# A change to a kernel

A Trainium2 kernel in raw Bass. Each change is traced through the code before it is run; then its result is given, and at the end why.

## The inputs

From the reference program:

~~~python
D_MODEL = 1024
BATCH = 1
SEQ = 256
DEPTH = 2
CHUNK = 64
Q_BLOCK = 128
NORM_EPS = 1e-6
MAX_STREAM_OFFSET = 4096
GDN_HEADS = 8
GDN_DK = 128
GDN_DV = 128
CONV_WIDTH = 4
GDN_QKV = 2 * GDN_HEADS * GDN_DK + GDN_HEADS * GDN_DV
GDN_Z = GDN_HEADS * GDN_DV
MLA_HEADS = 8
MLA_Q_LORA = 384
MLA_KV_LORA = 256
MLA_NOPE = 128
MLA_ROPE = 64
MLA_V = 128
MLA_QK_DIM = MLA_NOPE + MLA_ROPE
ROPE_BASE = 10000.0
D_FF = 4 * D_MODEL
N_BRANCHES = 2
PROJ_SIZES = (GDN_QKV, GDN_Z, GDN_HEADS, GDN_HEADS, MLA_Q_LORA, MLA_KV_LORA, MLA_ROPE, N_BRANCHES * D_MODEL)
PROJ_WIDTH = GDN_QKV + GDN_Z + 2 * GDN_HEADS + MLA_Q_LORA + MLA_KV_LORA + MLA_ROPE + N_BRANCHES * D_MODEL
kernel_name = "hybrid_gdn_mla_sandwich_trunk"
~~~

The reference program's inputs, by name, type and shape:

~~~text
x: float32 [1, 256, 1024]
positions: int32 [1, 256]
w_in: float32 [2, 1024, 6864]
conv_w: float32 [2, 4, 3072]
A_log: float32 [2, 8]
dt_bias: float32 [2, 8]
gdn_norm_w: float32 [2, 128]
q_a_norm_w: float32 [2, 384]
w_uq: float32 [2, 384, 1536]
kv_a_norm_w: float32 [2, 256]
w_ukv: float32 [2, 256, 2048]
w_branch_a: float32 [2, 1024, 1024]
w_branch_b: float32 [2, 1024, 1024]
w_out: float32 [2, 1024, 1024]
pre_mix_norm_w: float32 [2, 1024]
post_mix_norm_w: float32 [2, 1024]
pre_ffn_norm_w: float32 [2, 1024]
post_ffn_norm_w: float32 [2, 1024]
w_ff1: float32 [2, 1024, 4096]
w_ff2: float32 [2, 4096, 1024]
~~~

## The kernel

This version passes the check below. Parts that the changes do not touch are left out, as marked.

~~~python
from contextlib import ExitStack
import math
import numpy as np
import concourse.bass as bass
from concourse import mybir
F32 = mybir.dt.float32
F32R = mybir.dt.float32r
I32 = mybir.dt.int32
ALU = mybir.AluOpType
ACT = mybir.ActivationFunctionType
AX = mybir.AxisListType.X
P = 128
DEPTH, D, S = 2, 1024, 256
KD = D // P
NT = S // P
H, DK = 8, 128
ROPE, QL, KVL = 64, 384, 256
# ... lines 18 to 26 left out
QUAD = 32
PAIRS = [0, 2, 1, 3]
KK_BANK = [0, 1, 2, 0]
KS_BANK = [4, 3]
QK_BANK = [1, 3, 0, 2]
SIZES = [2, 4, 8, 16]
PRE_MIX, POST_MIX, PRE_FFN, POST_FFN, CONV = 0, KD, 2 * KD, 3 * KD, 4 * KD
QA = CONV + 4 * (QKV // P)
KVA = QA + KQ
GDN = KVA + KKV
# ... lines 37 to 43 stand in the diff
    jobs, n = [], 0
    for kind, numbers, pieces in (("lat", range(3), 2), ("k", range(1), 2), ("z", range(1), 2), ("k", range(1, 4), 2),
                                  ("z", range(1, 4), 2), ("v", range(2), 2), ("gate", range(1), 2), ("v", range(2, 4), 2),
                                  ("q", range(4), 2),
                                  ("kn", range(4), 0.5), ("vt", range(4), 0.5), ("uq", (4, 5, 0, 1, 2, 3), 1),
                                  ("gate", range(1, 8), 2), ("ya", range(4), 2), ("yb", range(4), 2),
                                  ("out", range(4), 2), ("ff1", range(16), 2), ("ff2", range(4), 8)):
        for i in numbers:
            jobs.append((kind, i, list(range(int(n), max(int(n) + 1, int(n + pieces))))))
            n += pieces
    return jobs, int(n)
JOBS, NPIECE = jobs_of_a_layer()
JOB = {(kind, i): j for j, (kind, i, _) in enumerate(JOBS)}
EVAC_BY_ACT = {"v", "q", "k", "uq", "kn", "vt", "z", "gate"}
NJOB = len(JOBS)
NACT_EVAC = sum(k in EVAC_BY_ACT for k, _, _ in JOBS)
NDVE_EVAC = NJOB - NACT_EVAC
def steps_through(n, job=False):
    if job:
        return sum(len(p) for _, _, p in JOBS[:n + 1])
    if n < 0:
        return n + 1
    return sum(len([q for q in p if q <= n]) for _, _, p in JOBS)
NSTEP = steps_through(NJOB - 1, job=True)
def evacs_through(j):
    mine = JOBS[j][0] in EVAC_BY_ACT
    return mine, sum((k in EVAC_BY_ACT) == mine for k, _, _ in JOBS[:j + 1])
def schedule():
    o = [("xsplit", 0), ("xsplit", 1), ("sq", 0), ("sq", 1), ("sqsum", 0), ("sq", 2), ("sq", 3), ("sqsum", 1)]
    late = []
    def job(kind, i, after=None):
        o.append(("job", JOB[kind, i]))
# ... lines 76 to 78 left out
    def half(kind, i):
        o.append(("half", JOB[kind, i]))
# ... lines 81 to 83 left out
    job("lat", 0)
    job("lat", 1)
    o += [("norm", 0), ("latn", 0)]
    job("lat", 2)
    half("k", 0)
    o.append(("latm", 0))
    job("k", 0)
    o += [("logits", 0), ("latl", 0), ("latn", 1), ("logits", 1)]
    half("z", 0)
    o += [("logits", 2), ("latm", 1), ("conv", 0)]
# ... lines 94 to 96 left out
    o.append(("gc", 0))
# ... lines 98 to 104 left out
    o += [("silu", 0), ("ksq", 0), ("silu", 1), ("ksq", 1), ("trig", 0)]
    job("k", 3)
    o += [("silu", 2), ("ksq", 2), ("conv", 3)]
    half("z", 1)
    o += [("ksum", 0), ("ksum", 1), ("ksc", 0), ("silu", 3), ("ksq", 3)]
    job("z", 1)
    o += [("kk", 0), ("kk", 1), ("ksum", 2), ("ksum", 3), ("ksc", 1), ("ksr", 0)]
    half("z", 2)
    o += [("kk", 2), ("kk", 3), ("x1", 0)]
# ... lines 114 to 118 left out
    behind = {n: [] for n in range(len(between) + 3)}
    for n in range(8):
        behind[2 * n + 2].append(("conv", 4 + n))
        behind[2 * n + 3].append(("silu", 4 + n))
    behind[0] += [("zsilu", i) for i in range(4)]
    for n, at_ in enumerate((7, 9, 10, 13)):
        behind[at_].insert(0, ("vtrans", n))
    for n, at_ in enumerate((1, 3)):
        behind[at_].insert(0, ("ktrans", n))
    steps = [[(step, lv)] for lv in range(len(SIZES)) for step in ("lvP", "lvV")]
    steps += [[(step, 0)] for step in ("pairP", "pairV", "lastP", "lastV")]
    steps += [[(step, 0), (step, 1)] for step in ("t_v0", "t_st", "t_ks", "t_v1")]
    for n, (kind, part, i) in enumerate(between):
        if n == 4:
            half("gate", 0)
        o.extend(steps[n])
        if n == 4:
            job("gate", 0)
# ... lines 137 to 143 stand in the diff
    o += behind[17]
    job("kn", 3)
    o += [("q2", 1), ("q2", 2), ("q2", 3), ("lnexp", 1), ("t_o", 0)]
    job("vt", 0)
    o += [("qk", 2), ("qk", 3), ("qd", 1)]
    job("vt", 1)
    job("vt", 2)
    o.append(("t_o", 1))
    job("vt", 3)
    o.append(("osq", 0))
    for n, i in enumerate((4, 5, 0, 1, 2, 3)):
        job("uq", i)
        if i >= 4:
            late.append(("qrope", i - 4))
        if 1 <= n <= 4:
            o.append(("onrm", n - 1))
        if n < 3:
            o.append(("osq", n + 1))
    o += [("exptanh", 0), ("sc", 0), ("osplit", 0), ("osplit", 1)]
    for n in range(6):
        job("gate", 1 + n)
        if n:
            o.append(("pv", n - 1))
        else:
            o.append(("sc", 1))
        o.append(("tr", n))
        if n + 2 < 6:
            o.append(("sc", n + 2))
# ... lines 172 to 174 left out
    o += [("pv", 5), ("lnexp", 2)]
# ... lines 176 to 184 left out
    o += [("ysum", 0), ("post", 0), ("fsplit_x", 0)]
    for i in range(16):
        o.append(("job", JOB["ff1", i]))
        if i == 0:
            o.append(("squares", 1))
        if i == 1:
            o.append(("norm", 1))
# ... lines 192 to 198 left out
    o += [("ysum", 1), ("post", 1)]
# ... lines 200 to 202 left out
def build(nc, x_in, pos_in, w_in, prm_in, cst_in, out):
    with ExitStack() as ctx:
# ... lines 205 to 219 left out
        cst = keep("cst", [P, NCST])
        prm_all = keep("prm_all", [P, DEPTH, NPRM])
        cosT = keep("cosT", [P, S])
        sinT = keep("sinT", [P, S])
        sq = [keep(f"sq{i}", [P, 512]) for i in range(2)]
# ... lines 225 to 254 left out
        krx = ph("krx", [P, S], 124)
        kra = ph("kra", [P, S], 125)
        rl = [ph(f"rl{i}", [P, S], 126 + i) for i in range(2)]
        krb = ph("krb", [64, S], 123)
        q2 = ph("q2", [P, H, S], 32)
# ... lines 260 to 263 left out
        qr = ph("qr", [P, 4, S], 107)
# ... lines 265 to 284 left out
        E = [ph(f"E{i}", [P, 512], 60 + 2 * i) for i in range(2)]
# ... lines 286 to 298 left out
        fr = [ph(f"fr{i}", [P, 512], 80 + 2 * i) for i in range(4)]
        pos_i = ph("pos_i", [P, S], 40, I32)
        ang = ph("ang", [P, 5, S], 41)
        dense = [psum(f"dense{i}") for i in range(3)]
        sides = ctx.enter_context(nc.psum_tensor("sides", [P, 5, 512], F32))
        side = [sides[:, i, :] for i in range(5)]
        k_squares = [sq[0], sq[1], rn[0], rn[1]]
        ident = cst[:, C_ID:C_ID + P]
        upto = cst[:, C_UT:C_UT + P]
        future = cst[:, C_NEG:C_NEG + P]
# ... lines 309 to 315 stand in the diff
        def along(ap, w):
            return ap.rearrange("p (n a) -> p n a", a=1).broadcast_to([P, ap.shape[1], w])
        def broadcast_gate(h, t):
            half, e = divmod(h, 4)
            c0 = e % 2 * S + t * P
            return sides[:, 2 * half + e // 2, c0:c0 + P]
        def broadcast_gates(half, t):
            return sides[:, 2 * half:2 * half + 2, :].rearrange("p b (e t c) -> p b e t c", e=2, t=NT)[:, :, :, t, :]
        def beta_places(ap):
            return ap.rearrange("p (t n) -> p t n", t=NT)[:, :, 8:16]
# ... lines 326 to 334 left out
        act_evac, dve_evac = S_("act_evac"), S_("dve_evac")
        rises_per_layer = {}
        def signal(name, rises):
            s = S_(name)
            rises_per_layer[s.name] = rises
            return s
        fu_hi, fu_lo = (signal("fu_hi", 8), signal("fu_lo", 8))
        x_hi, x_lo = (signal("x_hi", 8), signal("x_lo", 8))
        sq_sum_dve, sq_sum_pool = (signal("sq_sum_dve", 3), signal("sq_sum_pool", 2))
        x_by_pool, x_by_dve, y_add = (signal("x_by_pool", 4), signal("x_by_dve", 4), signal("y_add", 4))
        squared, sumsq, rnorm, x_mean = (signal("squared", 8), signal("sumsq", 2), signal("rnorm", 4), signal("x_mean", 1))
        pre_scaled, u_hi, u_lo = (signal("pre_scaled", 4), signal("u_hi", 4), signal("u_lo", 4))
        ab_mm, ab_z, ab_abs = (signal("ab_mm", 1), signal("ab_z", 2), signal("ab_abs", 1))
        ab_ex, ab_w, ab_ln, ab_rc = (signal("ab_ex", 1), signal("ab_w", 2), signal("ab_ln", 1), signal("ab_rc", 1))
        ab_sp, ab_a, ab_g, gc_mm = (signal("ab_sp", 3), signal("ab_a", 2), signal("ab_g", 1), signal("gc_mm", 1))
        gc_copied, gc_exp, conv_mid, silu_done = (signal("gc_copied", 4), signal("gc_exp", 2), signal("conv_mid", 72), signal("silu_done", 12))
        tap0, dt_mm, dt_arg, q_sq = (signal("tap0", 12), signal("dt_mm", 2), signal("dt_arg", 4), signal("q_sq", 4))
        vtrans_mm, vtrans_out, ks_sq, ks_mm = (signal("vtrans_mm", 4), signal("vtrans_out", 4), signal("ks_sq", 4), signal("ks_mm", 4))
        ks_eps, ks_inv, ks_beta, ks_ln, ks_root = (signal("ks_eps", 2), signal("ks_inv", 2), signal("ks_beta", 2), signal("ks_ln", 1),
# ... lines 354 to 360 stand in the diff
        x1_copied, x1_mask, x1_xt, x1_x = (signal("x1_copied", 4), signal("x1_mask", 1), signal("x1_xt", 1), signal("x1_x", 1))
        lv_p, lv_p_out, lv_v, lv_x, lv_xt = (signal("lv_p", 4), signal("lv_p_out", 4), signal("lv_v", 4), signal("lv_x", 4),
                                             signal("lv_xt", 4))
        zero_turn, xt_zeroed, w_zeroed, xt_diag, w_diag = (signal("zero_turn", 4), signal("xt_zeroed", 3), signal("w_zeroed", 1), signal("xt_diag", 4), signal("w_diag", 2))
        pair_p, pair_p_out, pair_v, pair_xt, pair_x = (signal("pair_p", 1), signal("pair_p_out", 1), signal("pair_v", 1),
                                                       signal("pair_xt", 2), signal("pair_x", 1))
        last_p, last_p_out, last_v, last_xt = (signal("last_p", 2), signal("last_p_out", 2), signal("last_v", 2), signal("last_xt", 2))
        t_v0m, t_v0o, t_stm, t_sto = (signal("t_v0m", 2), signal("t_v0o", 2), signal("t_stm", 2), signal("t_sto", 2))
# ... lines 369 to 375 stand in the diff
        pv_hi, pv_lo, h_sum = (signal("pv_hi", 6), signal("pv_lo", 6), signal("h_sum", 4))
        h_hi, h_lo, y_sq, y_mm = (signal("h_hi", 4), signal("h_lo", 4), signal("y_sq", 8), signal("y_mm", 2))
        y_r, y_scaled, f_sq = (signal("y_r", 4), signal("y_scaled", 8), signal("f_sq", 16))
        f_hi, f_lo = (signal("f_hi", 16), signal("f_lo", 16))
        block = ctx.enter_context(nc.Block())
        def due(l, s, n):
            return l * rises_per_layer[s.name] + n
        def products_done(l, j):
            return l * NSTEP + steps_through(j, job=True) + RING
        def unit(n):
            return (0, range(4 * n, 4 * n + 4)) if n < 2 else (1, range(2 * (n - 2), 2 * (n - 2) + 2))
        def conv_place(n):
            return [kT, vT, qT][n // 4], [H, 2 * H, 0][n // 4] + 2 * (n % 4)
        def conv_job(n):
            return JOB["kvq"[n // 4], n % 4]
        def heads_of(g):
            return range(4 * (g % 2), 4 * (g % 2) + 4)
        def piece_width(n):
            kind = next(k for k, _, p in JOBS if n in p)
            return KQ * 256 if kind == "uq" else PIECE
        def splits_wanted(l, what, n):
# ... lines 397 to 401 left out
            return l * NPIECE + {("xsplit", 1): 1 + l, ("sq", 0): 2 + l, ("sqsum", 1): 3 + l}.get((what, n), 0)
# ... lines 403 to 412 left out
        def _(sp):
# ... lines 414 to 429 left out
        def _(pe):
            mm = nc.tensor.matmul
            pe.sem_inc(steps_done, RING)
            def banks_free(l, j):
                if j >= 3:
                    by_act, n = evacs_through(j - 3)
                    if by_act:
                        pe.wait_ge(act_evac, l * NACT_EVAC + n)
                    else:
                        pe.wait_ge(dve_evac, l * NDVE_EVAC + n)
# ... lines 440 to 457 left out
            def half(l, j):
                def need(k):
                    if j == JOB["k", 0] and k % 2 == 0:
# ... lines 461 to 465 left out
            def job(l, j):
# ... lines 467 to 471 left out
                if kind in ("v", "q", "k", "z", "gate", "lat"):
                    a_, b_ = (xh, xl) if kind == "lat" else (uh, ul)
                    def need(k):
                        if kind == "lat" and i == 0:
# ... lines 476 to 484 left out
                elif kind in ("ya", "yb", "out"):
# ... lines 486 to 488 left out
                    def need(k):
                        if kind == "ya" and i == 0:
                            pe.wait_ge(on_lo, due(l, on_lo, k // 2 + 1))
# ... lines 492 to 497 left out
                elif kind == "uq":
# ... lines 499 to 543 left out
            def norm(l, w):
# ... lines 545 to 553 left out
            def logits(l, part):
                if part:
                    return
                pe.wait_ge(dve_evac, l * NDVE_EVAC + evacs_through(JOB["lat", 2])[1])
                for t in range(NT):
                    r = mm(side[2][:, 16 * t:16 * t + 16], krx[64:80, t * P:(t + 1) * P], cst[64:80, C_ID + 64:C_ID + 80],
                           start=True, stop=True)
                r.then_inc(ab_mm, 1)
            def gc(l, _):
# ... lines 563 to 578 left out
            def vtrans(l, i):
# ... lines 580 to 583 left out
                else:
                    pe.wait_ge(vtrans_out, due(l, vtrans_out, i))
# ... lines 586 to 589 left out
            def ksum(l, i):
# ... lines 591 to 600 left out
                r.then_inc(ks_mm, 1)
            def latn(l, i):
                if i == 0:
                    pe.wait_ge(lat_sq, due(l, lat_sq, 1))
                    for e in range(2):
                        r = mm(side[4][:, 0:S], ones, sq_kv[:, e * S:(e + 1) * S], start=(e == 0), stop=(e == 1))
                    r.then_inc(lat_mm, 1)
                else:
                    pe.wait_ge(lat_arg, due(l, lat_arg, 1))
                    pe.wait_ge(lat_sq, due(l, lat_sq, 3))
# ... lines 611 to 619 stand in the diff
                    pe.wait_ge(ktrans_out, due(l, ktrans_out, 1))
                else:
                    pe.wait_ge(ks_eps, due(l, ks_eps, 1))
                for e in range(4):
                    r = nc.tensor.transpose(side[4][:, e * P:(e + 1) * P], kT[:, 4 * half + e, 0:P], ident)
                r.then_inc(ktrans_mm, 1)
            def kk(l, n):
                g = PAIRS[n]
                pe.wait_ge(silu_done, due(l, silu_done, 2 if n < 2 else 4))
                if n < 3:
# ... lines 630 to 636 left out
            def qk(l, n):
# ... lines 638 to 668 left out
            def pairP(l, _):
# ... lines 670 to 677 left out
            def pairV(l, _):
# ... lines 679 to 690 left out
            def lastP(l, _):
# ... lines 692 to 698 left out
            def lastV(l, _):
# ... lines 700 to 707 left out
            def t_v0(l, half):
                pe.wait_ge(last_xt, due(l, last_xt, 1))
                pe.wait_ge(vtrans_out, due(l, vtrans_out, 1 + 2 * half))
# ... lines 711 to 714 left out
            def t_st(l, half):
                pe.wait_ge(t_v0o, due(l, t_v0o, half + 1))
                pe.wait_ge(last_xt, due(l, last_xt, 2))
# ... lines 718 to 738 left out
                    cols = slice(e * P, (e + 1) * P)
                    mm(side[1 - half][:, cols], vn0[:, h, :], AT[:, half, e, :], start=True, stop=True)
                    mm(side[3 - half][:, cols], st[:, h, :], qd[:, h, :], start=True, stop=False)
                    r = mm(side[3 - half][:, cols], vn1[:, h, :], AT[:, 2 + half, e, :], start=False, stop=True)
                r.then_inc(t_om, 1)
            def onrm(l, i):
                pe.wait_ge(on_sq, due(l, on_sq, i + 1))
                if i < 2:
                    pe.wait_ge(t_oo, due(l, t_oo, 2))
# ... lines 748 to 760 stand in the diff
                if n == 0:
                    pe.wait_ge(t_oo, due(l, t_oo, 2))
                    pe.wait_ge(kr_out, due(l, kr_out, 2))
                    pe.wait_ge(qr_out, due(l, qr_out, 2))
                    pe.wait_ge(act_evac, l * NACT_EVAC + evacs_through(JOB["uq", 1])[1])
                elif n == 1:
                    pe.wait_ge(act_evac, l * NACT_EVAC + evacs_through(JOB["uq", 3])[1])
                else:
                    pe.wait_ge(sm_mask, due(l, sm_mask, n - 1))
                for e, h in enumerate(hs):
                    o_ = side[n % 2][:, e * w:(e + 1) * w]
                    mm(o_, qn[:, h, qt * P:(qt + 1) * P], kn[:, h, 0:w], start=True, stop=False)
                    r = mm(o_, qr[:, h // 2, qt * P:(qt + 1) * P], krz[:, h % 2, 0:w],
                           start=False, stop=True)
                r.then_inc(sc_mm, 1)
            def tr(l, n):
# ... lines 777 to 781 left out
                for e in range(4):
                    r = nc.tensor.transpose(side[2][:, e * P:(e + 1) * P], E[n % 2][:, e * P:(e + 1) * P], ident)
                r.then_inc(tr_mm, 1)
            def pv(l, n):
# ... lines 786 to 793 left out
                    for kt in range(qt + 1):
                        p_ = PT[n % 2][:, (e * (qt + 1) + kt) * P:(e * (qt + 1) + kt + 1) * P]
                        r = mm(o_, vt[:, kt, h, :], p_, start=(kt == 0), stop=(kt == qt))
                r.then_inc(pv_mm, 1)
            def ysum(l, w):
                pe.wait_ge(y_add, due(l, y_add, 2 * w + 2))
                for n in range(2):
                    if n:
                        pe.wait_ge(y_sq, due(l, y_sq, 4 * w + 4))
                    for e in range(2):
# ... lines 804 to 812 stand in the diff
                        do[what](l, n)
        @block.scalar
        def _(act):
            A = nc.scalar.activation
            def copy(o_, i_):
                return A(o_, i_, ACT.Copy)
            def split_hi(n):
                s = n % RING
                w = piece_width(n % NPIECE)
                act.wait_ge(loaded[s], (n // RING + 1) * 16)
# ... lines 823 to 834 left out
            def xsplit(l, part):
# ... lines 836 to 842 left out
            def sq_(l, n):
# ... lines 844 to 847 left out
            def squares(l, _):
                for n in range(4, 8):
                    sq_(l, n)
            def norm(l, w):
# ... lines 852 to 864 left out
            def fsplit_x(l, _):
# ... lines 866 to 871 left out
            def logits(l, part):
# ... lines 873 to 884 left out
            def job(l, j):
                kind, i, _ = JOBS[j]
                bank = dense[j % 3]
                if kind not in EVAC_BY_ACT and kind not in ("lat", "out", "ff2"):
# ... lines 889 to 891 left out
                if kind in ("v", "q", "k"):
                    n = 4 * "kvq".index(kind) + i
                    dst, chunk0 = conv_place(n)
                    for c in range(2):
                        x_ = A(dst[:, 2 * (n % 4) + c, :], bank[:, c * S:(c + 1) * S], ACT.Identity,
                               scale=prm_all[:, l, CONV + 3 * (QKV // P) + chunk0 + c:CONV + 3 * (QKV // P) + chunk0 + c + 1])
                    x_.then_inc(tap0, 1)
                    if n >= 2:
                        act.wait_ge(conv_mid, due(l, conv_mid, 6 * (n - 1)))
                    copy(cb[n % 2][:], bank[:]).then_inc(act_evac, 1)
                elif kind == "lat":
                    if i < 2:
                        A(sq_kv[:] if i == 0 else sq_q[:, 0:512], bank[:], ACT.Square).then_inc(lat_sq, 1)
                    else:
                        A(sq_q[:, 512:768], bank[:, 0:S], ACT.Square).then_inc(lat_sq, 1)
# ... lines 907 to 912 stand in the diff
                    c = slice(2 * (i % 4), 2 * (i % 4) + 2)
                    A(gates[:, i // 4, c, :] if i else gate0[:], bank[:], ACT.Tanh, scale=0.5).then_inc(act_evac, 1)
                elif kind == "vt":
                    h0 = 4 * (i // 2)
                    if i == 0:
                        act.wait_ge(kr_out, due(l, kr_out, 2))
                    copy(vt[:, i % 2, h0:h0 + 4, :], bank[:]).then_inc(act_evac, 1)
                elif kind == "z":
                    copy(zs[:, pair, :], bank[:]).then_inc(act_evac, 1)
                elif kind in ("out", "ff2"):
# ... lines 923 to 925 left out
                    A(sq[min(i, 1)][:], bank[:], ACT.Square).then_inc(y_sq, 1)
            def silu(l, n):
                dst = conv_place(n)[0][:, 2 * (n % 4):2 * (n % 4) + 2, :]
                act.wait_ge(conv_mid, due(l, conv_mid, 6 * (n + 1)))
                A(dst, dst, ACT.Silu).then_inc(silu_done, 1)
            def zsilu(l, i):
                z_ = zs[:, 2 * i:2 * i + 2, :]
                act.wait_ge(act_evac, l * NACT_EVAC + evacs_through(JOB["z", i])[1])
                A(z_, z_, ACT.Silu).then_inc(z_silu, 1)
            def ksq(l, i):
                act.wait_ge(silu_done, due(l, silu_done, i + 1))
                A(k_squares[i][:], kT[:, 2 * i:2 * i + 2, :].rearrange("p c s -> p (c s)"), ACT.Square).then_inc(ks_sq, 1)
            def ksr(l, _):
                nc.scalar.preload_act_table_set("natural_log_exp_and_others")
                act.wait_ge(ks_eps, due(l, ks_eps, 2))
                A(beta_places(sm[:, 3, :]), beta_places(sm[:, 0, :]), ACT.Ln).then_inc(ks_ln, 1)
                act.wait_ge(ks_ln, due(l, ks_ln, 1))
                A(beta_places(sm[:, 4, :]), beta_places(sm[:, 3, :]), ACT.Exp, scale=0.5).then_inc(ks_root, 1)
            def q2_(l, i):
                pair = slice(2 * i, 2 * i + 2)
                act.wait_ge(silu_done, due(l, silu_done, 9 + i))
                act.wait_ge(vtrans_mm, due(l, vtrans_mm, 4))
                A(q2[:, pair, :], qT[:, pair, :], ACT.Square, scale=math.sqrt(EPS) * DK).then_inc(q_sq, 1)
            def osq(l, i):
                act.wait_ge(t_oo, due(l, t_oo, i // 2 + 1))
# ... lines 951 to 956 stand in the diff
                    A(cosT[:], ang[:, 0, :], ACT.Sin).then_inc(s_trig_a, 1)
                    A(sinT[:], ang[:, 1, :], ACT.Sin).then_inc(s_trig_a, 1)
            def lnexp(l, _):
                nc.scalar.preload_act_table_set("natural_log_exp_and_others")
            def eg(l, half):
                if half == 0:
                    act.wait_ge(gc_copied, due(l, gc_copied, 4))
                    A(sm[:, 11, :], sm[:, 9, :], ACT.Exp).then_inc(gc_exp, 1)
                    A(sm[:, 13, :], sm[:, 10, :], ACT.Exp).then_inc(gc_exp, 1)
                act.wait_ge(dt_arg, due(l, dt_arg, 2 + 2 * half))
# ... lines 967 to 972 left out
            def latn(l, n):
# ... lines 974 to 977 left out
            def lat_scale(l, n):
# ... lines 979 to 983 left out
            def x1(l, _):
# ... lines 985 to 990 left out
            def pairP(l, _):
# ... lines 992 to 999 left out
            def pairV(l, _):
# ... lines 1001 to 1008 left out
            def lastP(l, _):
# ... lines 1010 to 1012 left out
            def lastV(l, _):
                for t in range(2):
                    act.wait_ge(last_v, due(l, last_v, t + 1))
                    A(XT[0:64, 2 * t:2 * t + 2, :, 64:128], side[2 + t][0:64, :].rearrange("p (g e c) -> p g e c", g=2, e=4),
                      ACT.Copy, scale=-1.0).then_inc(last_xt, 1)
# ... lines 1018 to 1030 left out
            def osplit(l, i):
                act.wait_ge(on_z, due(l, on_z, i + 1))
                copy(oh[:, 2 * i:2 * i + 2, :], oT[:, 2 * i:2 * i + 2, :]).then_inc(on_hi, 1)
            def sc(l, n):
                act.wait_ge(sm_sub, due(l, sm_sub, n + 1))
                A(E[n % 2][:], E[n % 2][:], ACT.Exp, scale=float((DK + ROPE) ** -0.5)).then_inc(sm_exp, 1)
            def tr(l, n):
# ... lines 1038 to 1041 left out
            def pv(l, n):
                qt, hs = unit(n)
                nh = len(hs)
                act.wait_ge(pv_mm, due(l, pv_mm, n + 1))
                copy(ah[:, hs[0]:hs[0] + nh, qt * P:(qt + 1) * P], side[3 + n % 2][:, 0:nh * P]).then_inc(pv_hi, 1)
            def exptanh(l, _):
                nc.scalar.preload_act_table_set("exp_and_others")
            def hsplit(l, i):
                act.wait_ge(h_sum, due(l, h_sum, i + 1))
                A(hh[:, 2 * i:2 * i + 2, :], hA[:, 2 * i:2 * i + 2, :], ACT.Copy, scale=0.5).then_inc(h_hi, 1)
            def post(l, w):
                act.wait_ge(y_mm, due(l, y_mm, w + 1))
                rsqrt(l, y_r, w, rn[0][:, 0:S], side[1][:, 0:S], 1.0 / D, 0.0)
# ... lines 1055 to 1061 stand in the diff
            act.dma_start(prm_all[:], prm_in).then_inc(s_prm, 16)
            act.dma_start(pos_i[:], pos_in).then_inc(s_tab, 16)
            act.dma_start(cst[:, C_FREQ:NCST], cst_in[:, C_FREQ:NCST]).then_inc(s_tab, 16)
            act.wait_ge(s_x[1], 16)
            act.dma_start(cst[:, 0:C_FREQ], cst_in[:, 0:C_FREQ]).then_inc(s_in, 16)
            act.wait_ge(s_tab, 2 * 16)
            act.wait_ge(s_bias, 3)
            copy(sel[:], cst[:, C_SEL:C_SEL + 8]).then_inc(s_sel, 1)
            for l in range(DEPTH):
                for (what, n), pieces in steps_with_splits(l):
                    for p_ in pieces:
                        split_hi(p_)
                    if what in do:
                        do[what](l, n)
        @block.vector
        def _(dve):
            V = nc.vector
            TT, TS, STT = V.tensor_tensor, V.tensor_scalar, V.scalar_tensor_tensor
# ... lines 1080 to 1083 left out
            def split_lo(n):
# ... lines 1085 to 1087 left out
                TT(wlo[s][:, 0:w], raw[s][:, 0:w], f32(whi[s][:, 0:w]), ALU.subtract).then_inc(lo_ready, 1)
# ... lines 1089 to 1093 left out
            def xsplit(l, part):
# ... lines 1095 to 1097 left out
            def sqsum(l, n):
                c = 4 * n
                dve.wait_ge(squared, due(l, squared, 2 * n + 2))
                TT(usq[:, c:c + 2, :], usq[:, c:c + 2, :], usq[:, c + 2:c + 4, :], ALU.add).then_inc(sq_sum_dve, 1)
                if n:
                    dve.wait_ge(sq_sum_dve, due(l, sq_sum_dve, 2))
                    TT(usq[:, 0:2, :], usq[:, 0:2, :], usq[:, 4:6, :], ALU.add).then_inc(sq_sum_dve, 1)
            def norm(l, w):
# ... lines 1106 to 1108 left out
                def low(c):
                    pair = slice(2 * c, 2 * c + 2)
                    dve.wait_ge(u_hi, due(l, u_hi, c + 1))
                    TT(ul[:, pair, :], utmp[:, pair, :], f32(uh[:, pair, :]), ALU.subtract).then_inc(u_lo, 1)
# ... lines 1113 to 1119 left out
            def logits(l, part):
                by_t = lambda n: sm[:, n, :].rearrange("p (t n) -> p t n", t=NT)
                over_t = lambda ap: ap.rearrange("p (a n) -> p a n", a=1).broadcast_to([P, NT, H])
                if part == 0:
                    dve.wait_ge(ab_mm, due(l, ab_mm, 1))
                    raw_ = side[2][:, 0:32].rearrange("p (t n) -> p t n", t=NT)
                    TT(by_t(0)[:, :, 0:8], raw_[:, :, 0:8], over_t(prm_all[:, l, DTB:DTB + H]), ALU.add).then_inc(ab_z, 1)
                    TS(by_t(0)[:, :, 8:16], raw_[:, :, 8:16], -1.0, None, ALU.mult).then_inc(ab_z, 1)
                elif part == 1:
# ... lines 1129 to 1135 left out
                    TT(sm[:, 5, :], sm[:, 5, :], sm[:, 6, :], ALU.mult).then_inc(ab_sp, 1)
                else:
                    dve.wait_ge(ab_sp, due(l, ab_sp, 1))
                    dve.wait_ge(ab_ln, due(l, ab_ln, 1))
                    TT(sm[:, 7, :], sm[:, 4, :], sm[:, 5, :], ALU.subtract).then_inc(ab_sp, 1)
# ... lines 1141 to 1146 left out
            def gc(l, _):
# ... lines 1148 to 1153 left out
                TT(sm[:, 10, :], side[2][:, 32:64], sm[:, 9, :], ALU.subtract).then_inc(gc_copied, 1)
                TT(gcT[QUAD:QUAD + 8, :], side[2][0:8, 128:384], f32(gcT[0:8, :]), ALU.subtract).then_inc(gc_copied, 1)
            def conv(l, n):
                dst, chunk0 = conv_place(n)
                dve.wait_ge(tap0, due(l, tap0, n + 1))
                dve.wait_ge(act_evac, l * NACT_EVAC + evacs_through(conv_job(n))[1])
                for back in range(1, 4):
                    for c in range(2):
                        m = 2 * (back - 1) + c
                        y_, x_ = dst[:, 2 * (n % 4) + c, back:], cb[n % 2][:, c, 0:S - back]
# ... lines 1164 to 1175 left out
            def ksc(l, half):
# ... lines 1177 to 1181 left out
                TT(half_places(sm[:, 2, :], half), half_places(sm[:, 1, :], half), half_places(sm[:, 8, :], half),
                   ALU.mult).then_inc(ks_beta, 1)
            def vtrans(l, i):
# ... lines 1185 to 1187 left out
                TT(vtok[:, t, 4 * half:4 * half + 4, :], heads4(side[4][:]), along(small(4, t, 4 * half, 8), P),
                   ALU.mult).then_inc(vtrans_out, 1)
            def latn(l, n):
                dve.wait_ge(lat_mm, due(l, lat_mm, n + 1))
                dve.wait_ge(x_mean, due(l, x_mean, 1))
                STT(rl[n][:], side[4][:, 0:S], 1.0 / (QL if n else KVL), xm[:], ALU.mult, ALU.add).then_inc(lat_arg, 1)
            def lat_scale(l, n):
                a_, b_ = (2, 5) if n else (0, 2)
                dve.wait_ge(lat_r, due(l, lat_r, 2 * n + 2))
                dve.wait_ge(dve_evac, l * NDVE_EVAC + evacs_through(JOB["lat", 2 * n])[1])
                TT(latT[:, a_:b_, :], latT[:, a_:b_, :], over_heads(rl[n][:], b_ - a_), ALU.mult).then_inc(lat_norm, 1)
            def lat_low(l, n):
                a_, b_ = (2, 5) if n else (0, 2)
                dve.wait_ge(lat_hi, due(l, lat_hi, n + 1))
                TT(latl[:, a_:b_, :], latT[:, a_:b_, :], f32(lath[:, a_:b_, :]), ALU.subtract).then_inc(lat_lo, 1)
# ... lines 1203 to 1211 stand in the diff
                dve.wait_ge(kr_b, due(l, kr_b, 2))
                for e in range(2):
                    TT(krz[64 * e:64 * (e + 1), e, :], krb[:], kra[0:64, :], ALU.add).then_inc(kr_out, 1)
# ... lines 1215 to 1222 stand in the diff
            def heads4(ap):
                return ap.rearrange("p (e c) -> p e c", e=4)
            def small(slot, t, h0, first=0):
                a_ = 16 * t + first + h0
                return sm[:, slot, a_:a_ + 4]
            def ktrans(l, half):
                dve.wait_ge(ktrans_mm, due(l, ktrans_mm, half + 1))
                dve.wait_ge(gc_exp, due(l, gc_exp, 2))
                TT(ktok[:, 4 * half:4 * half + 4, :], heads4(side[4][:]), along(small(13, 0, 4 * half), P),
                   ALU.mult).then_inc(ktrans_out, 1)
            def kk(l, n):
# ... lines 1234 to 1241 left out
            def qk(l, n):
                g = PAIRS[n]
                dve.wait_ge(qk_mm, due(l, qk_mm, n + 1))
                TT(AT[:, g], heads4(side[QK_BANK[n]][:]), DT[:, g], ALU.mult).then_inc(qk_out, 1)
            def x1(l, _):
# ... lines 1247 to 1249 left out
                TT(XTq[:], XTq[:], each(minus_below1), ALU.mult).then_inc(x1_mask, 1)
                dve.wait_ge(x1_mask, due(l, x1_mask, 1))
                TT(XTq[:], XTq[:], each(ident_q), ALU.add).then_inc(x1_xt, 1)
# ... lines 1253 to 1256 left out
            def lvP(l, lv):
                mask = cst[:, C_LV + 16 * lv:C_LV + 16 * (lv + 1)].rearrange("p (a b c) -> p a b c", a=1, b=1).broadcast_to([P, 4, 4, 16])
                dve.wait_ge(lv_p, due(l, lv_p, lv + 1))
                TT(PBq[:, :, :, 0:16], sides[:, 0:4, 0:64].rearrange("p e (g c) -> p e g c", g=4), mask, ALU.mult).then_inc(lv_p_out, 1)
            def lvV(l, lv):
# ... lines 1262 to 1264 left out
                TT(x_, x_, sides[:, 0:4, 0:64].rearrange("p e (b s) -> p e b s", s=s), ALU.subtract).then_inc(lv_x, 1)
                dve.wait_ge(lv_x, due(l, lv_x, lv + 1))
                V.transpose(flat(XTq), flat(Xq)).then_inc(lv_xt, 1)
            def t_v0(l, half):
                dve.wait_ge(t_v0m, due(l, t_v0m, half + 1))
                TT(vn0[:, 4 * half:4 * half + 4, :], heads4(side[half][:]), along(small(2, 0, 4 * half, 8), P),
                   ALU.mult).then_inc(t_v0o, 1)
            def t_v1(l, half):
                dve.wait_ge(t_v1m, due(l, t_v1m, half + 1))
                TT(vn1[:, 4 * half:4 * half + 4, :], heads4(side[2 + half][:]), along(small(2, 1, 4 * half, 8), P),
                   ALU.mult).then_inc(t_v1o, 1)
            def t_ks(l, half):
                hs = slice(4 * half, 4 * half + 4)
                dve.wait_ge(t_ksm, due(l, t_ksm, half + 1))
                TT(rr[:, hs, :], heads4(side[half][:]), along(small(11, 1, 4 * half), P), ALU.mult).then_inc(t_kst, 1)
                dve.wait_ge(t_kst, due(l, t_kst, half + 1))
                TT(rr[:, hs, :], vtok[:, 1, hs, :], rr[:, hs, :], ALU.subtract).then_inc(t_kso, 1)
# ... lines 1282 to 1285 left out
            def osplit(l, i):
                p_ = slice(2 * i, 2 * i + 2)
                dve.wait_ge(on_hi, due(l, on_hi, i + 1))
                TT(ol[:, p_, :], oT[:, p_, :], f32(oh[:, p_, :]), ALU.subtract).then_inc(on_lo, 1)
            def sc(l, n):
                qt, hs = unit(n)
                nh, w = len(hs), P * (qt + 1)
                e_ = E[n % 2][:].rearrange("p (e c) -> p e c", e=nh)
# ... lines 1294 to 1297 left out
                TT(e_, side[n % 2][:].rearrange("p (e c) -> p e c", e=nh), over_heads(mask, nh), ALU.add).then_inc(sm_mask, 1)
# ... lines 1299 to 1301 left out
                TT(e_, e_, along(mx[:, 0:nh], w), ALU.subtract).then_inc(sm_sub, 1)
# ... lines 1303 to 1307 left out
                TT(e_, e_, along(rs[:, 0:nh], w), ALU.mult).then_inc(sm_out, 1)
            def pv(l, n):
# ... lines 1310 to 1313 left out
                TT(al[where], side[3 + n % 2][:, 0:nh * P].rearrange("p (e c) -> p e c", e=nh), f32(ah[where]),
                   ALU.subtract).then_inc(pv_lo, 1)
            def job(l, j):
                kind, i, _ = JOBS[j]
# ... lines 1318 to 1323 left out
                if kind == "ya":
                    dve.wait_ge(act_evac, l * NACT_EVAC + evacs_through(JOB["gate", i])[1])
                    STT(hA[:, pair, :], gates[:, 0, pair, :] if i else gate0[:], 1.0, b2, ALU.add, ALU.mult).then_inc(dve_evac, 1)
                elif kind == "lat":
# ... lines 1328 to 1331 left out
                    if i == 2:
                        dve.wait_ge(rnorm, due(l, rnorm, 2))
                        x_ = TT(krx[0:80, :], bank[0:80, S:2 * S], rn[1][0:80, 0:S], ALU.mult)
                    x_.then_inc(dve_evac, 1)
                elif kind in ("out", "ff2"):
# ... lines 1337 to 1341 left out
                    x_.then_inc(dve_evac, 1)
                elif kind == "yb":
                    dve.wait_ge(act_evac, l * NACT_EVAC + evacs_through(JOB["gate", 4 + i])[1])
                    STT(hB[i % 2][:].rearrange("p (c s) -> p c s", c=2), gates[:, 1, pair, :], 1.0, b2, ALU.add,
                        ALU.mult).then_inc(dve_evac, 1)
                    dve.wait_ge(dve_evac, l * NDVE_EVAC + evacs_through(j)[1])
                    TT(hA[:, pair, :], hA[:, pair, :], hB[i % 2][:].rearrange("p (c s) -> p c s", c=2),
                       ALU.add).then_inc(h_sum, 1)
                elif kind == "ff1":
                    if i == 0:
                        dve.wait_ge(rnorm, due(l, rnorm, 4))
                    STT(fr[i % 4][:].rearrange("p (c s) -> p c s", c=2), b2, 0.0, over_heads(rn[1][:, 0:S], 2), ALU.max,
                        ALU.mult).then_inc(dve_evac, 1)
# ... lines 1355 to 1358 left out
            def post(l, w):
                dve.wait_ge(y_r, due(l, y_r, 2 * w + 2))
                dve.wait_ge(dve_evac, l * NDVE_EVAC + evacs_through(JOB["ff2" if w else "out", 3])[1])
                def times_norm(c):
                    pair = slice(2 * c, 2 * c + 2)
                    TT(yT[:, pair, :], yT[:, pair, :], over_heads(rn[0][:, 0:S], 2), ALU.mult).then_inc(y_scaled, 1)
                def add(c):
                    dve.wait_ge(y_scaled, due(l, y_scaled, 4 * w + c + 1))
                    pair = slice(2 * c, 2 * c + 2)
                    TT(xT[:, pair, :], xT[:, pair, :], yT[:, pair, :], ALU.add).then_inc(x_by_dve, 1)
# ... lines 1369 to 1389 left out
            def fsplit(l, i):
                dve.wait_ge(f_hi, due(l, f_hi, i + 1))
                TT(fl[:, 2 * i:2 * i + 2, :], fr[i % 4][:].rearrange("p (c s) -> p c s", c=2),
                   f32(fh[:, 2 * i:2 * i + 2, :]), ALU.subtract).then_inc(f_lo, 1)
            do = dict(xsplit=xsplit, sqsum=sqsum, norm=norm, logits=logits, gc=gc, dt=dt, ksc=ksc, vtrans=vtrans, conv=conv, latn=latn, latm=lat_scale, latl=lat_low, kr=kr_, qrope=qrope, ktrans=ktrans,
                      kk=kk, qk=qk, x1=x1, lvP=lvP, lvV=lvV, t_v0=t_v0, t_v1=t_v1, t_ks=t_ks, onrm=onrm, osplit=osplit, sc=sc, pv=pv, job=job,
# ... lines 1396 to 1401 left out
            for l in range(DEPTH):
                for (what, n), pieces in steps_with_splits(l):
                    for p_ in pieces:
                        split_lo(p_)
                    if what in do:
                        do[what](l, n)
        @block.gpsimd
        def _(pool):
# ... lines 1410 to 1415 left out
            def sign(l, _):
                if l == 0:
                    pool.wait_ge(s_trig_a, 2)
                    nc.gpsimd.tensor_scalar(sinT[:], sinT[:], cst[:, C_FREQ + 1:C_FREQ + 2], None, ALU.mult).then_inc(s_sin, 1)
            def squares(l, _):
# ... lines 1421 to 1423 left out
            def yadd(l, n):
# ... lines 1425 to 1427 left out
                G(sq[0][:], sq[0][:], sq[1][:], ALU.add).then_inc(y_add, 1)
            def zero(l, _):
# ... lines 1430 to 1440 left out
            def osq(l, i):
# ... lines 1442 to 1444 left out
                G(sq[i % 2][:], sq[i % 2][:], q2[:, pair, :].rearrange("p c s -> p (c s)"), ALU.add).then_inc(on_sq, 1)
# ... lines 1446 to 1450 left out
            def fsplit(l, i):
                pool.wait_ge(dve_evac, l * NDVE_EVAC + evacs_through(JOB["ff1", i])[1])
# ... lines 1453 to 1458 left out
            do = dict(squares=squares, yadd=yadd, sign=sign, qd=qd_, zero=zero, osq=osq, osplit=osplit, fsplit=fsplit, post=post)
# ... lines 1460 to 1474 left out
            step(GS(A_(2), A_(2), cst[:, C_FREQ:C_FREQ + 1], None, ALU.mult))
            for dst, shift, add in ((0, 0.25, 0.5 * math.pi), (1, 0.0, 0.0)):
# ... lines 1477 to 1480 left out
                step(G(A_(dst), A_(4), A_(2), ALU.add))
                step(GS(A_(4), A_(3), -t2, None, ALU.mult))
                step(G(A_(dst), A_(4), A_(dst), ALU.add))
                step(GS(A_(4), A_(3), -t3, None, ALU.mult))
                step(G(A_(dst), A_(4), A_(dst), ALU.add))
                step(GS(A_(dst), A_(dst), add, None, ALU.add))
                step(GS(A_(dst), A_(dst), PI_BELOW, -PI_BELOW, ALU.min, ALU.max))
            pool.wait_ge(s_in, 16)
            for l in range(DEPTH):
                for what, n in ORDER:
                    if what in do:
                        do[what](l, n)
def constants():
    c = np.zeros((P, NCST), np.float32)
    i = np.arange(P)
    c[:, C_ID:C_ID + P] = np.eye(P)
    c[:, C_UT:C_UT + P] = i[:, None] <= i[None, :]
    c[:, C_NEG:C_NEG + P] = np.where(i[:, None] > i[None, :], -1e30, 0.0)
    q, r = i[:, None] % QUAD, np.arange(QUAD)
    c[:, C_M1:C_M1 + QUAD] = np.where((r[None, :] % 2 == 1) & (q == r[None, :] - 1), -1.0, 0.0)
    c[:, C_IQ:C_IQ + QUAD] = q == r[None, :]
    for lv, s in enumerate(SIZES):
# ... lines 1503 to 1509 stand in the diff
    c[:, C_FREQ + 2] = i < ROPE
    c[:, C_FREQ + 3] = i >= ROPE
    c[:, C_FREQ + 1] = np.where(i % ROPE < ROPE // 2, -1.0, 1.0)
    c[:, C_SEL:C_SEL + 8] = (i[:, None] % QUAD == np.arange(8)[None, :]) & (i[:, None] < 2 * QUAD)
    return c
def blocks(w, k0, kn_, cols):
    a = w[k0 * P:(k0 + kn_) * P][:, cols]
    return a.reshape(kn_, P, -1).transpose(1, 0, 2).reshape(P, -1)
def lay_out_weights(w_in, w_uq, w_ukv, w_a, w_b, w_out, w_ff1, w_ff2):
# ... lines 1519 to 1522 left out
    g0 = kr0 + ROPE
    r = np.arange
    pieces = []
    per_head = DK + ROPE
    for lyr in range(DEPTH):
# ... lines 1528 to 1530 left out
        krope = kr0 + r(ROPE)
        last = np.concatenate([w_in[lyr][:, np.concatenate([cq0 + 256 + r(128), krope, z0 + H * DK + r(2 * H)])],
                               np.zeros((D, 48), np.float32)], axis=1)
        for kind, i, _ in JOBS:
            if kind == "lat":
# ... lines 1536 to 1545 left out
            elif kind == "uq":
                if i < 4:
                    cols = np.concatenate([(2 * i + e) * per_head + r(DK) for e in range(2)])
                else:
                    cols = np.concatenate([(4 * (i - 4) + e) * per_head + DK + r(ROPE) for e in range(4)])
# ... lines 1551 to 1585 left out
~~~

## The check

Each version is built for the chip and then run in the instruction-level simulator with its race detector on. The run must end, and the outputs must be finite and agree with the reference within bounds. A version can fail by a data race, a semaphore race, a deadlock, NaN or inf, wrong values, a read of memory that it has not written, or a refusal by the build. The simulator fills memory that was never written with NaN and refuses most reads of bytes that still belong to an earlier tile. The race detector takes semaphore waits and drains, with what follows from them, as order. Queue order serves between TensorE's matmuls and transposes, except in the row-tile case below; on another engine it does not order a compute instruction's write after an earlier compute instruction's read, whatever the distance. It also counts as data races, when nothing orders them, two engines on one PSUM bank and 32-partition quadrant, reads included; two matmuls from different row tiles of one tiling mode into one bank and quadrant; and two Pool instructions in which different Q7 cores both read or both write the same 16 partitions, the cores being counted from each operand's start partition. A wait on an engine's compute instruction covers its earlier compute instructions. Most reads of SBUF or PSUM bytes last written under another tensor's name are refused, padding included.

## Change 1, to the kernel above

~~~diff
--- before.py
+++ after.py
@@ -37,7 +37,7 @@
 ALOG = GDN + 1
 DTB = ALOG + H
 NPRM = DTB + H
-C_ID, C_UT, C_NEG, C_M1, C_IQ, C_LV, C_ONE, C_PERM, C_AM, C_FREQ = 0, 128, 256, 384, 416, 448, 512, 640, 768, 1024
+C_ID, C_UT, C_NEG, C_M1, C_IQ, C_LV, C_ONE, C_AM, C_FREQ = 0, 128, 256, 384, 416, 448, 512, 640, 896
 C_SEL = C_FREQ + 4
 NCST = C_SEL + 8
 def jobs_of_a_layer():
@@ -137,7 +137,7 @@
         part(kind, i)
         o.extend(behind[n])
     job("kn", 0)
-    o += behind[16] + [("q2", 0)]
+    o += behind[16] + [("krswap", 0), ("q2", 0)]
     job("kn", 1)
     o += [("qk", 0), ("qk", 1), ("qd", 0), ("sign", 0), ("kr", 0)]
     job("kn", 2)
@@ -309,7 +309,6 @@
         minus_below1 = cst[:, C_M1:C_M1 + QUAD]
         ident_q = cst[:, C_IQ:C_IQ + QUAD]
         ones = cst[:, C_ONE:C_ONE + P]
-        perm = cst[:, C_PERM:C_PERM + P]
         amask = cst[:, C_AM:C_AM + S]
         def over_heads(ap, n):
             return ap.rearrange("p (a w) -> p a w", a=1).broadcast_to([P, n, ap.shape[1]])
@@ -354,7 +353,7 @@
                                                    signal("ks_root", 1))
         lat_sq, lat_mm, lat_arg = (signal("lat_sq", 3), signal("lat_mm", 2), signal("lat_arg", 2))
         lat_r, lat_norm, lat_hi, lat_lo = (signal("lat_r", 4), signal("lat_norm", 2), signal("lat_hi", 2), signal("lat_lo", 2))
-        kr_mm, kr_b, kr_out, ktrans_mm = (signal("kr_mm", 1), signal("kr_b", 2), signal("kr_out", 2), signal("ktrans_mm", 2))
+        kr_swapped, kr_b, kr_out, ktrans_mm = (signal("kr_swapped", 2 * 16), signal("kr_b", 2), signal("kr_out", 2), signal("ktrans_mm", 2))
         ktrans_out, kk_mm, dec_exp = (signal("ktrans_out", 2), signal("kk_mm", 4), signal("dec_exp", 4))
         dec_eg, kk_out, qd_out = (signal("dec_eg", 2), signal("kk_out", 4), signal("qd_out", 2))
         qk_mm, qk_out, z_silu = (signal("qk_mm", 4), signal("qk_out", 4), signal("z_silu", 4))
@@ -369,7 +368,7 @@
         t_ksm, t_kst, t_kso, t_v1m = (signal("t_ksm", 2), signal("t_kst", 2), signal("t_kso", 2), signal("t_v1m", 2))
         t_v1o, t_om, t_oo, o_sq, on_sq = (signal("t_v1o", 2), signal("t_om", 2), signal("t_oo", 2), signal("o_sq", 4), signal("on_sq", 4))
         on_mm, on_r, on_o, on_z = (signal("on_mm", 4), signal("on_r", 8), signal("on_o", 4), signal("on_z", 4))
-        on_hi, on_lo, qr_mm, qr_b = (signal("on_hi", 4), signal("on_lo", 4), signal("qr_mm", 2), signal("qr_b", 4))
+        on_hi, on_lo, qr_swapped, qr_b = (signal("on_hi", 4), signal("on_lo", 4), signal("qr_swapped", 8 * 16), signal("qr_b", 4))
         qr_out, sc_mm, sm_mask, sm_max = (signal("qr_out", 2), signal("sc_mm", 6), signal("sm_mask", 6), signal("sm_max", 6))
         sm_sub, sm_exp, sm_sum, sm_rec = (signal("sm_sub", 6), signal("sm_exp", 6), signal("sm_sum", 6), signal("sm_rec", 6))
         sm_out, tr_mm, tr_out, pv_mm = (signal("sm_out", 6), signal("tr_mm", 6), signal("tr_out", 6), signal("pv_mm", 6))
@@ -611,9 +610,6 @@
                     for e in range(3):
                         r = mm(side[4][:, 0:S], ones, sq_q[:, e * S:(e + 1) * S], start=(e == 0), stop=(e == 2))
                     r.then_inc(lat_mm, 1)
-            def kr_(l, _):
-                pe.wait_ge(vtrans_out, due(l, vtrans_out, 4))
-                mm(side[4][0:64, 0:S], perm[0:64, 0:64], krx[0:64, :], start=True, stop=True).then_inc(kr_mm, 1)
             def ktrans(l, half):
                 pe.wait_ge(silu_done, due(l, silu_done, 2 + 2 * half))
                 if half:
@@ -748,13 +744,6 @@
                 else:
                     pe.wait_ge(on_r, due(l, on_r, 2 * (i - 2) + 1))
                 mm(side[2 + i % 2][:], ones, sq[i % 2][:], start=True, stop=True).then_inc(on_mm, 1)
-            def qrope(l, i):
-                if i == 0:
-                    pe.wait_ge(kr_out, due(l, kr_out, 2))
-                else:
-                    pe.wait_ge(qr_b, due(l, qr_b, 2 * i - 1))
-                pe.wait_ge(act_evac, l * NACT_EVAC + evacs_through(JOB["uq", 4 + i])[1])
-                mm(side[4][:], perm, qr[:, 2 * i:2 * i + 2, :], start=True, stop=True).then_inc(qr_mm, 1)
             def sc(l, n):
                 qt, hs = unit(n)
                 w = P * (qt + 1)
@@ -804,9 +793,9 @@
                         r = mm(side[1][:, 0:S], ones, sq[n][:, e * S:(e + 1) * S], start=(n == 0 and e == 0),
                                stop=(n == 1 and e == 1))
                 r.then_inc(y_mm, 1)
-            do = dict(norm=norm, logits=logits, dt=dt, job=job, gc=gc, vtrans=vtrans, ksum=ksum, latn=latn, kr=kr_, ktrans=ktrans, kk=kk, qk=qk,
+            do = dict(norm=norm, logits=logits, dt=dt, job=job, gc=gc, vtrans=vtrans, ksum=ksum, latn=latn, ktrans=ktrans, kk=kk, qk=qk,
                       lvP=lvP, lvV=lvV, pairP=pairP, pairV=pairV, lastP=lastP, lastV=lastV, half=half, t_v0=t_v0, t_st=t_st, t_ks=t_ks, t_v1=t_v1, t_o=t_o, onrm=onrm,
-                      sc=sc, tr=tr, pv=pv, ysum=ysum, qrope=qrope)
+                      sc=sc, tr=tr, pv=pv, ysum=ysum)
             for l in range(DEPTH):
                 for what, n in ORDER:
                     if what in do:
@@ -907,6 +896,11 @@
                 elif kind == "uq":
                     dst = qn[:, pair, :] if i < 4 else qr[:, 2 * (i - 4):2 * (i - 4) + 2, :]
                     copy(dst, bank[:]).then_inc(act_evac, 1)
+                    if i >= 4:
+                        act.wait_ge(act_evac, l * NACT_EVAC + evacs_through(j)[1])
+                        for b in range(4):
+                            act.dma_start(E[i - 4][32 * b:32 * (b + 1), :],
+                                          dst[32 * (b ^ 1):32 * (b ^ 1) + 32].rearrange("p c s -> p (c s)")).then_inc(qr_swapped, 16)
                 elif kind == "kn":
                     copy(kn[:, pair, :], bank[:]).then_inc(act_evac, 1)
                 elif kind == "gate":
@@ -951,6 +945,11 @@
                 if i >= 2:
                     act.wait_ge(on_mm, due(l, on_mm, i - 1))
                 A(sq[i % 2][:], oT[:, 2 * i:2 * i + 2, :].rearrange("p c s -> p (c s)"), ACT.Square).then_inc(o_sq, 1)
+            def krswap(l, _):
+                act.wait_ge(dve_evac, l * NDVE_EVAC + evacs_through(JOB["lat", 2])[1])
+                act.wait_ge(last_xt, due(l, last_xt, 2))
+                for b in range(2):
+                    act.dma_start(krb[32 * b:32 * (b + 1), :], krx[32 * (1 - b):32 * (1 - b) + 32, :]).then_inc(kr_swapped, 16)
             def trig(l, _):
                 if l == 0:
                     act.wait_ge(s_trig, 24)
@@ -1055,7 +1054,7 @@
             def fsplit(l, i):
                 act.wait_ge(f_sq, due(l, f_sq, i + 1))
                 copy(fh[:, 2 * i:2 * i + 2, :], fr[i % 4][:]).then_inc(f_hi, 1)
-            do = dict(xsplit=xsplit, trig=trig, sq=sq_, squares=squares, norm=norm, fsplit_x=fsplit_x, logits=logits, job=job, silu=silu, ksq=ksq, ksr=ksr, q2=q2_, osq=osq, lnexp=lnexp, latn=latn, latm=lat_scale,
+            do = dict(xsplit=xsplit, trig=trig, krswap=krswap, sq=sq_, squares=squares, norm=norm, fsplit_x=fsplit_x, logits=logits, job=job, silu=silu, ksq=ksq, ksr=ksr, q2=q2_, osq=osq, lnexp=lnexp, latn=latn, latm=lat_scale,
                       dexp=dexp, eg=eg, zsilu=zsilu, x1=x1, pairP=pairP, pairV=pairV, lastP=lastP, lastV=lastV, t_st=t_st, t_o=t_o, onrm=onrm, osplit=osplit, sc=sc, tr=tr, pv=pv, exptanh=exptanh,
                       hsplit=hsplit, post=post, fsplit=fsplit)
             nc.scalar.preload_act_table_set("natural_log_exp_and_others")
@@ -1203,9 +1202,9 @@
             def kr_(l, _):
                 if l == 0:
                     dve.wait_ge(s_sin, 1)
-                dve.wait_ge(kr_mm, due(l, kr_mm, 1))
+                dve.wait_ge(kr_swapped, due(l, kr_swapped, 2 * 16))
                 dve.wait_ge(lat_lo, due(l, lat_lo, 2))
-                TT(krb[:], side[4][0:64, 0:S], sinT[0:64, :], ALU.mult).then_inc(kr_b, 1)
+                TT(krb[:], krb[:], sinT[0:64, :], ALU.mult).then_inc(kr_b, 1)
                 TT(kra[0:64, :], krx[0:64, :], cosT[0:64, :], ALU.mult).then_inc(kr_b, 1)
                 V.memset(krz[64:128, 0, :], 0.0)
                 V.memset(krz[0:64, 1, :], 0.0)
@@ -1215,8 +1214,8 @@
             def qrope(l, i):
                 q_ = qr[:, 2 * i:2 * i + 2, :]
                 tmp = E[i][:].rearrange("p (c s) -> p c s", c=2)
-                dve.wait_ge(qr_mm, due(l, qr_mm, i + 1))
-                TT(tmp, side[4][:].rearrange("p (c s) -> p c s", c=2), over_heads(sinT[:], 2), ALU.mult).then_inc(qr_b, 1)
+                dve.wait_ge(qr_swapped, due(l, qr_swapped, 4 * 16 * (i + 1)))
+                TT(tmp, tmp, over_heads(sinT[:], 2), ALU.mult).then_inc(qr_b, 1)
                 TT(q_, q_, over_heads(cosT[:], 2), ALU.mult).then_inc(qr_b, 1)
                 dve.wait_ge(qr_b, due(l, qr_b, 2 * i + 2))
                 TT(q_, q_, tmp, ALU.add).then_inc(qr_out, 1)
@@ -1503,7 +1502,6 @@
         pair_of_column = np.arange(16) // s
         c[:, C_LV + 16 * lv:C_LV + 16 * (lv + 1)] = q // s == 2 * pair_of_column[None, :] + 1
     c[:, C_ONE:C_ONE + P] = 1.0
-    c[:, C_PERM:C_PERM + P] = i[:, None] == (i[None, :] ^ (ROPE // 2))
     c[:, C_AM + P:C_AM + 2 * P] = np.where(i[None, :] // CHUNK > i[:, None] // CHUNK, -1e30, 0.0)
     freq = np.float32(10000.0) ** (-np.arange(0, ROPE, 2, dtype=np.float32) / np.float32(ROPE))
     c[:, C_FREQ] = freq[i % (ROPE // 2)]
~~~

### Trace

1. The diff, hunk by hunk.
   - Constants: `C_PERM` goes. `C_AM` becomes 640, `C_FREQ` 896, `C_SEL` 900 and `NCST` 908.
   - Schedule: `("krswap", 0)` is added after `behind[16]`, before `("q2", 0)`.
   - The `perm` view is deleted.
   - Signals: `kr_mm` becomes `kr_swapped` (32 per layer), and `qr_mm` becomes `qr_swapped` (128 per layer).
   - TensorE: `kr_` and `qrope` are deleted, with their writes to `side[4]` and their entries in `do`.
   - ScalarE: job `uq` with `i >= 4` issues four DMAs from `qr` into `E[i - 4]`. The new `krswap` issues two DMAs from `krx` into `krb`.
   - VectorE: `kr_` multiplies `krb` in place, and `qrope` multiplies `E[i]` in place.
   - `constants()` loses the permutation.

2. Constants layout. `C_ONE` covers 512 to 640. `C_AM` covers 640 to 896, and its written half is 768 to 896. `C_FREQ` to `C_FREQ + 3` cover 896 to 900, then `C_SEL` covers eight columns to 908. The loads `cst[:, C_FREQ:NCST]` and `cst[:, 0:C_FREQ]` still cover every column once. All the printed uses are symbolic.

3. Values of the swap. The old matrix mapped i to `i ^ 32`. For `krx`, b = 0 copies rows 32..63 to 0..31, and b = 1 copies rows 0..31 to 32..63. For `qr`, b = 0, 1, 2, 3 takes source blocks 1, 0, 3, 2. This is the same permutation. Shapes are [32, 256] to [32, 256], and [32, 2, 256] flattened to [32, 512] against [32, 512].

4. Legality of the DMAs. Source and destination are SBUF, partitions come from dim 0 alone, and the issuing engine is ScalarE. The Trainium skill's DMA page ties casts to GpSimd. `krx`, `krb`, `qr` and `E` are all made by `ph` without a dtype argument, unlike `pos_i`, so the two sides agree and nothing is cast.

5. `krswap` data. The writer of `krx` is VectorE job `lat` 2, which ends in `then_inc(dve_evac, 1)`, and `krswap` waits for that count. The wait on `last_xt` 2 adds the finish of the triangular solve. Two DMAs give 32. VectorE waits `due(l, kr_swapped, 2 * 16)`, that is 32 and then 64 in layer 1. The next layer's DMAs lie behind this layer's `kr_out`, since ScalarE waits on it in job `vt` 0. So only the full sum of those two DMAs can meet the wait. Other tenants of `krb`'s place are among the omitted allocations.

6. Do the removed waits on `kr_mm` matter to `krz` and `kra`? That wait put VectorE behind TensorE's work through `qk` 1. The order is `("qk", 0), ("qk", 1), ..., ("kr", 0)`, and VectorE's `qk` does `dve.wait_ge(qk_mm, due(l, qk_mm, n + 1))`, so the count 2 still covers TensorE through job `kn` 1. The in-place product on `krb` increments `kr_b`, and the sums into `krz` wait for `kr_b` 2.

7. Removed use of `side[4]`. Its waits were `vtrans_out` 4, `kr_out` 2, `qr_b` and `act_evac`. A later TensorE user is `pv` 1 (`side[3 + n % 2]`). By then TensorE has passed `sc` 0 with `pe.wait_ge(qr_out, due(l, qr_out, 2))`. This stands on VectorE after `qrope` 1, hence after the `vtrans` reads. No bank conflict follows from the removal.

8. The `qr` DMAs, first trip. ScalarE does `copy(dst, bank[:]).then_inc(act_evac, 1)` and then waits for that same evacuation, so the DMA reads finished data. Four DMAs for `uq` 4 each add 16 to `qr_swapped`, reaching 64. VectorE's `qrope` 0 waits for 64, and `qrope` 1 for 128. `tmp` then holds swapped data and `q_` is overwritten only after the wait, which the wait is meant to make safe.

9. Can other increments meet the wait for 64? `uq` 5 is the very next job: the order is `(4, 5, 0, 1, 2, 3)`. Its four DMAs increment the same `qr_swapped`. Between the two groups ScalarE runs `osq` 1, waiting for `t_oo` 1, and then job `uq` 5 with its evacuation and its own `act_evac` wait. None of the printed lines waits on `qr_swapped`, `qr_b` or `qr_out`.

10. Does TensorE hold `uq` 5 back until `qrope` 0 has passed? `banks_free` looks at j − 3. The jobs are `vt` 0..3, `uq` 4, `uq` 5, so that is `vt` 2, evacuated by ScalarE. TensorE's own `qrope`, which waited on `kr_out` and `qr_b`, is deleted. The remaining path is the weight piece of `uq` 5, whose low part VectorE writes in `split_lo`. The lines that assign pieces to steps, and those that drain `late`, are left out. Only a piece split after `qrope` 0 in VectorE's order would give an order, and that is not shown. The name `late` suggests that `qrope` comes behind at least its own job.

11. Arithmetic of the mixture. Say three DMAs of the first group have landed (48), the fourth has 10 of 16 engines done (58), and `uq` 5's DMAs have given 6 early increments. The count is 64 while part of `E[0]` is unwritten and part of `qr` unread. The Trainium skill's DMA page warns of this case: two DMAs in flight on one semaphore fill each other's counts, and completion is not FIFO per issuing engine. For 32 partitions by rows, k is 16, and each engine finishes by itself. Queue order on ScalarE therefore closes nothing.

12. What would follow. VectorE could read `E[0]` and overwrite `qr[:, 0:2, :]` while DMAs of the first group still run. That is a data race underneath, but the first rule broken is the wait that different increments can meet. `qrope` 1's wait for 128 needs every increment of the layer and is sound.

13. Deadlock. `krswap` needs `lat` 2 and `last_xt`, both earlier. `kr_` needs `krswap` and `sign`, and `vt` 0 needs `kr_out`. `qrope` needs DMAs that do not depend on it. No cycle appears in the printed lines.

14. Weighing. The layout, permutation, `krb` count and removed PSUM waits close on printed lines. The wait for 64 on `qr_swapped` is exposed to the second group's increments, with no printed order between them. Only an unseen placement of VectorE's weight splits could save it. The forecast is a semaphore race at `qrope` 0 in layer 0, with the data race on `E[0]` and `qr` as its consequence.

Verdict before the run: it fails with a semaphore race (chance of passing: 24 in 100).

### Result

The version failed with a semaphore race.

~~~text
SemaphoreRace: Activation (I-10944) increments semaphore 228:qr_swapped from 64 to 80 and is not ordered after DVE (I-12855)'s wait for it >= 64, which can be met by Activation (I-10932) (incremented it to 16), Activation (I-10933) (incremented it to 32), Activation (I-10934) (incremented it to 48), Activation (I-10935) (incremented it to 64) and also by Activation (I-10933) (incremented it to 32), Activation (I-10934) (incremented it to 48), Activation (I-10935) (incremented it to 64) and this update: on hardware the wait may pass after either.
~~~

## Trying a fix

Step 9 found it, with step 11's arithmetic: the wait for 64 is `qrope` 0's; I-10932 to I-10935 are the DMAs of `uq` 4, and I-10944 is the first DMA of `uq` 5, whose 16 can stand in for those of I-10932.

~~~diff
--- before.py
+++ after.py
@@ -899,4 +899,6 @@
                     if i >= 4:
                         act.wait_ge(act_evac, l * NACT_EVAC + evacs_through(j)[1])
+                        if i == 5:
+                            act.wait_ge(qr_swapped, due(l, qr_swapped, 4 * 16))
                         for b in range(4):
                             act.dma_start(E[i - 4][32 * b:32 * (b + 1), :],
~~~

ScalarE now issues the DMAs of `uq` 5 only after all 64 of `uq` 4, so they are ordered after every increment that `qrope` 0 counts. The new wait needs only DMAs already issued by ScalarE, so it closes no cycle; layer 1 counts 192, after `qrope` 1's 128. No semaphore is added. The remaining risk is a hidden data race with left-out earlier tenants of the places of `E` or `krb`. Chance of passing: 83 in 100.

The patched version passed the check.

The run confirms that ordering the DMAs of `uq` 5 behind those of `uq` 4 removes the race; the check found no other fault, and nothing was run on a chip. The patch is a real cure, but it adds more order than needed: the groups touch different bytes, and their overlap is given up. ScalarE's work after the wait is held too. A semaphore of its own for each group would also meet the rule without that order.

## Why change 1 failed

The deciding rule, which the message shows broken, is this: an increment that a `wait_ge` does not count, but that could stand in for one that it counts, must be ordered after that wait, or after the increments that it counts. Before the change, TensorE's `qrope` 1 waited on `qr_b` before its matmul raised `qr_mm`. A chip could be harmed too: `qrope` 0 could read an unfilled part of `E[0]` or overwrite `qr` under a DMA, though how often is not run.

The trace in hindsight. Steps 9 to 11 decided it. Step 9's "None of the printed lines waits on `qr_swapped`, `qr_b` or `qr_out`" holds only of ScalarE's lines between the two groups: VectorE's `qrope` and TensorE's `sc` have such waits.

Step 10 left a doubt on the omitted weight splits and `late` lines; the message settles that they give no order. Its "The remaining path" and step 14's "Only an unseen placement" were too strong: left-out waits in TensorE's or ScalarE's `job` could have given an order as well, and the message shows that they do not. Step 5 left `krb`'s other tenants to omitted allocations; the patched version keeps `krswap` and passed in the simulator.

To carry over. When groups of DMAs or other instructions share one counting semaphore, check for every wait on it whether a later group's increments can come before that wait has passed. If they can, give each group its own semaphore, make the wait count every increment of both groups, or order the later group after the wait or after the increments that it counts.
